# A change to a kernel

A Trainium2 kernel in raw Bass. Each change is traced through the code before it is run; then its result is given, and at the end why.

## The inputs

From the reference program:

~~~python
D_MODEL = 1024
BATCH = 1
SEQ = 256
DEPTH = 1
N_MEM = 256
EPS = 1e-6
NEG = -1e30
A_HEADS = 16
A_HEAD_DIM = 64
A_WIDTH = A_HEADS * A_HEAD_DIM
MOBA_BLOCK = 256
MOBA_TOPK = 3
MOBA_Q_CHUNK = 32
ROPE_THETA = 10000.0
B_HEADS = 8
B_KEY_DIM = 128
B_VAL_DIM = D_MODEL // B_HEADS
B_KEY_WIDTH = B_HEADS * B_KEY_DIM
B_VAL_WIDTH = B_HEADS * B_VAL_DIM
HGRN_CHUNK = 64
X_HEADS = 4
X_HEAD_DIM = D_MODEL // X_HEADS
FFN_HIDDEN = ((8 * D_MODEL + 3 * 256 - 1) // (3 * 256)) * 256
IN_WIDTHS = (A_WIDTH, A_WIDTH, A_WIDTH, B_KEY_WIDTH, B_KEY_WIDTH, B_VAL_WIDTH, B_VAL_WIDTH, D_MODEL, D_MODEL)
IN_WIDTH = A_WIDTH * 3 + B_KEY_WIDTH * 2 + B_VAL_WIDTH * 2 + D_MODEL * 2
DEPTH_2 = 2
CTX_LEN = 256
GRID_W = 64
N_MIXERS = 2
N_LAYERS_A = (DEPTH_2 + 1) // 2
N_LAYERS_B = DEPTH_2 // 2
BRANCH_WIDTH = D_MODEL
DA_HEAD_DIM = 64
DA_HEADS = BRANCH_WIDTH // (2 * DA_HEAD_DIM)
DA_QK_WIDTH = DA_HEADS * 2 * DA_HEAD_DIM
DA_IN_WIDTH = 2 * DA_QK_WIDTH + 2 * BRANCH_WIDTH
def setup_inputs(seed=0):
    out = dict(first_inputs(seed))
    for name, value in second_inputs(seed + 1).items():
        if name != "x":
            out[name + "_2"] = value
    return out
def setup_inputs(seed=0):
    import zlib
    import numpy as np
    out = dict(_drawn_inputs(seed))
    spreads = {}
    factors = {'norm_mix_g': 5.298,
     'hgrn_lb_logits': 2.695,
     'hgrn_norm_g': 7.691,
     'norm_x_g': 8.0,
     'norm_mem_g': 8.0,
     'norm_ffn_g': 3.948,
     'final_norm_g': 2.808,
     'ada_b_2': 2.678,
     'post_g_2': 2.721,
     'a_subln_g_2': 3.35,
     'b_qk_g_2': 8.0}
    for name, (base, spread) in spreads.items():
        noise = np.random.default_rng([zlib.crc32(name.encode()), seed]).standard_normal(out[name].shape)
        drawn = base * np.exp(spread * noise) if base else spread * noise
        out[name] = __import__('jax').numpy.asarray(drawn.astype(out[name].dtype))
    for name, factor in factors.items():
        out[name] = (out[name] * factor).astype(out[name].dtype)
    return out
~~~

## The kernel

This version passes the check below. Parts that the changes do not touch are left out, as marked.

~~~python
import math
from contextlib import ExitStack
import numpy as np
import concourse.bass as bass
from concourse import mybir
F32 = mybir.dt.float32
F32R = mybir.dt.float32r
I32 = mybir.dt.int32
U32 = mybir.dt.uint32
ALU = mybir.AluOpType
ACT = mybir.ActivationFunctionType
AX_X = mybir.AxisListType.X
P = 128
T = 256
D = 1024
DT = D // P
EPS = 1e-6
NEG = -1e30
FFN = 2816
FT = FFN // P
A_HEADS, A_HD = 16, 64
B_HEADS = 8
X_HEADS, X_HD = 4, 256
DA_HEADS, DA_HD = 8, 64
GQ_HEADS, GQ_KV, GQ_HD = 8, 2, 128
# ... lines 26 to 43 left out
def program(nc, dram, out_dram):
    ctx = ExitStack()
    with ctx:
# ... lines 47 to 60 left out
        def slab(name, i, shape, dt=F32, extra=0):
            return place(name, [P] + shape, dt, slab0 + i * SLAB + extra)
# ... lines 63 to 69 left out
        rt = ms
# ... lines 71 to 76 left out
        tab2 = place("tab2", [P, 4, T], F32, hmask_at)
        cs1 = place("cs1", [P, 2, T])
        cols = place("cols", [P, NCOLS])
        ada = place("ada", [P, 48, 2])
# ... lines 81 to 88 left out
        Q, K = slab("Q", 3, [DT, T]), slab("K", 4, [DT, T])
        V = slab("V", 5, [2, D])
        qb, fb, og = slab("qb", 6, [DT, T]), slab("fb", 7, [DT, T]), slab("og", 9, [DT, T])
# ... lines 92 to 98 left out
        qk = [slab("qk0", 5, [2, 4, T]), slab("qk1", 12, [2, 4, T])]
        KX, VX = slab("KX", 13, [DT, T]), slab("VX", 0, [2, D])
        HH, HLo = slab("HH", 7, [DT, T], F32R), slab("HLo", 8, [DT, T], F32R)
        GH, GL = slab("GH", 1, [DT, T], F32R), slab("GL", 2, [DT, T], F32R)
        hres = slab("hres", 3, [DT, T])
        NH, NL = slab("NH", 5, [DT, T], F32R), slab("NL", 6, [DT, T], F32R)
        QX = slab("QX", 7, [DT, T])
# ... lines 106 to 123 stand in the diff
        sc_bank = [psum("score0"), psum("score1")]
        pt_bank, o_bank, sum_bank = psum("pt_bank"), psum("o_bank"), psum("sum_bank")
        hg_banks = [(sc_bank[0], sc_bank[1]), (pt_bank, o_bank)]
        def sem(name):
            return ctx.enter_context(nc.semaphore(name))
# ... lines 129 to 151 left out
        transposed, pt_ready, pv_done, heads_out = (sem(n) for n in ("transposed", "pt_ready", "pv_done", "heads_out"))
        gates_ready = sem("gates_ready")
        hg_qk, hg_scored, hg_taken, hg_att, hg_pv, hg_out = (sem(n) for n in
# ... lines 155 to 163 left out
        steps = []
        tiles = []
        n_lin = [0]
        n_split = [0]
        n_ada = [0]
# ... lines 169 to 174 stand in the diff
                k = 0
                while k < kts and part != 1:
                    n = min(DT, kts - k)
                    tile = {"stage": stage, "t": tt, "k": k, "n": n, "kind": kind, "i": len(tiles)}
                    if kind == "split":
                        tile["s"] = n_split[0]
                        n_split[0] += 1
                    else:
                        tile["a"] = n_ada[0]
                        n_ada[0] += 1
                    tiles.append(tile)
                    pieces.append(tile)
                    k += n
            g = n_lin[0]
            n_lin[0] += 1
            stage_last[stage] = g
            slot = len(rot_uses)
            if evac[0] == "silu":
                rot_uses.append(("lin", g + 1))
                n_gate[0] += 1
            elif evac[0] == "zgate":
                n_z[0] += 1
                rot_uses.append(("z", n_z[0]))
            if part == 0:
                n_half[0] += 1
            pos = n_split[0]
            s = {"g": g, "pieces": pieces, "feat": feat, "op": op, "w": width, "evac": evac, "part": part,
                 "t": t, "stage": stage, "pos": pos, "kind": kind, "kts": kts, "half": n_half[0],
                 "slot": slot, "z": n_z[0], "gate": n_gate[0], "first_slot": None if feat or kind != "split" else (pos - 2) % HL}
            assert feat or (pos % 2 == 0)
# ... lines 205 to 211 stand in the diff
            n = n_norm[0]
            n_norm[0] += 1
            return {"n": n, "inv": 1.0 / n_in, "w": W}
        def new_sq(N, k, src, tts, K):
# ... lines 216 to 219 left out
        def sq_step(N, k, src, K=DT, after=None):
            s = new_sq(N, k, src, N["w"] // P, K)
            s["after"] = after
            s["pos"] = n_split[0]
            steps.append(("sq", s))
        def rt_step(N):
            steps.append(("rt", {"N": N, "n": N["n"], "tts": N["w"] // P}))
        def bc_step(N):
            N["r"] = n_bc[0]
            n_bc[0] += 1
            steps.append(("bc", {"N": N, "n": N["n"], "r": N["r"], "tts": N["w"] // P, "w": N["w"]}))
        def bc_with(N):
            lin_s = steps[-1][1]
            bc_step(N)
            lin_s["bc"] = steps.pop()[1]
        def gain_step(k, src, gain, H, L, after=None):
# ... lines 236 to 239 left out
        def shift_step(N, layer, st, src, H, L):
            first = n_op[0]
            n_op[0] += DT
            n_hi[0] += DT
            steps.append(("shift", {"N": N, "layer": layer, "st": st, "src": src, "H": H, "L": L, "op0": first,
                                    "hi0": n_hi[0] - DT, "u0": n_u[0], "pos": n_split[0]}))
            n_u[0] += DT
        def post_step(N, layer, st, y, res, k):
            n_res[0] += 1
            steps.append(("post", {"N": N, "layer": layer, "st": st, "y": y, "res": res, "k": k, "res_n": n_res[0]}))
            return n_res[0]
        lin_sq = [None]
        n_norm, n_sq, n_bc, n_op, n_hi, n_u, n_res, n_gate, n_half = ([0] for _ in range(9))
        units = []
        combos = []
        groups = []
        n_rope = [0]
        def rope_step(dst, halves, cos, sin, after_g=None, after_res=None):
            steps.append(("rope", {"r": n_rope[0], "dst": dst, "half": halves, "cos": cos, "sin": sin,
                                   "after_g": after_g, "after_res": after_res, "slot": len(rot_uses)}))
            n_rope[0] += 1
            rot_uses.append(("rope", n_rope[0]))
        def ada_some(k):
            for _ in range(k):
                if n_ada[0] < 48:
                    lin_step("ada", n_ada[0], DT, True, None, 2, "ada", "ada")
        def attention(new_units, fill):
            todo = []
            for cb in new_units:
                cb["c"] = len(combos)
                combos.append(cb)
                for u in cb["units"]:
                    u["u"] = len(units)
                    u["c"] = cb["c"]
                    units.append(u)
                cb["pvo"], cb["g0"] = len(pvs), len(groups)
                if cb["pv"]:
                    cb["o"] = len(pvs)
                    pvs.append(cb)
                    if cb["last"]:
                        cb["grp"] = len(groups)
                        groups.append(cb)
                todo.append(cb)
            for u in todo[0]["units"]:
                steps.append(("score_mm", u))
                steps.append(("score_exp", u))
            prev = None
            for j, cb in enumerate(todo):
                steps.append(("pscale", cb))
                nxt = todo[j + 1]["units"] if j + 1 < len(todo) else []
                for u in nxt:
                    steps.append(("score_mm", u))
                if prev is not None and prev["pv"]:
                    steps.append(("values", prev))
                fill()
                steps.append(("transp", cb))
                for u in nxt:
                    steps.append(("score_exp", u))
                if prev is not None and prev["pv"]:
                    steps.append(("values_out", prev))
                prev = cb
            steps.append(("values", prev))
            steps.append(("values_out", prev))
        pvs = []
        NX = new_norm(D, T)
        ops = []
# ... lines 306 to 311 left out
        def feat8(stage, op, evac, width=T, kts=DT, fill=None):
            for t in range(8):
                lin_step(stage, t, kts, True, op, width, evac)
                if fill:
                    fill(t)
# ... lines 317 to 339 left out
        def head_a(h):
# ... lines 341 to 346 left out
            vh = [V[:, i, h * 64:h * 64 + 64] for i in range(2)]
# ... lines 348 to 362 left out
        attention([head_a(h) for h in range(A_HEADS)], fill_w)
# ... lines 364 to 374 left out
        g_br_attn = stage_last["br_attn"]
        ops = []
        for k in range(DT):
            gain_step(k, memT[:, k, :], "norm_mem", MH[:, k, :], ML[:, k, :])
            ops.append(n_op[0])
        MW = operand(MH, ML, ops=ops)
        kv = [("k_x", t, ("R", KX, NM), True) for t in range(8)] + [("v_x", t, ("tok", VX, t, NM), False) for t in range(0, 8, 2)]
# ... lines 382 to 409 stand in the diff
            n_op[0] += 1
# ... lines 411 to 435 stand in the diff
            for dv in range(2):
                for kt in range(2):
                    pv.append((dv * 256, 256, VX[:, kt, h * 256 + dv * 128:h * 256 + dv * 128 + 128],
                               (kt * 256, 256), kt == 0, kt == 1))
            return {"units": [u], "blocks": [(0, 0), (128, 256), (256, 128), (384, 384)], "out": (0, 128), "pv": pv,
# ... lines 441 to 470 stand in the diff
            lin_step("q_2", t, DT, True, W2, 2 * T, ("act", Q2))
            if t:
                rope_step(Q2[:, t - 1, 0:T], 32, tab2[:, 0, :], tab2[:, 1, :], n_lin[0] - 2)
        for t in range(8):
            lin_step("k_2", t, DT, True, W2, 2 * T, ("act", K2))
            rope_step(K2[:, t - 1, 0:T] if t else Q2[:, 7, 0:T], 32, tab2[:, 0, :], tab2[:, 1, :], n_lin[0] - 2)
# ... lines 477 to 482 left out
        def head_da(h):
            made = []
            vh = [V2[:, i, h * 128:h * 128 + 128] for i in range(4)]
            for part in range(3):
                us = []
                for s in range(2):
                    qq = Q2[64 * s:64 * s + 64, h, :]
                    kk_ = K2[64 * s:64 * s + 64, h, :]
                    if part < 2:
                        segs = [(0, 512, None)]
                        mm = [(0, 512, qq[:, part * 128:part * 128 + 128], kk_, True, True)]
                    else:
                        segs = [(0, 256, None), (256, 256, None)]
                        mm = [(i * 256, 256, qq[:, 256 + i * 128:384 + i * 128], kk_[:, 256:512], True, True)
                              for i in range(2)]
                    us.append({"segs": segs, "scale": DA_HD ** -0.5, "rt": None, "mm": mm, "need_g": stage_last["v_2"],
# ... lines 499 to 581 stand in the diff
            made = []
            for part in range(2):
                u = {"segs": [(0, 512, None)], "scale": GQ_HD ** -0.5, "need_g": stage_last["v_3"], "need_rope": roped_3,
                     "rt": rt[:, q_norms[h]["n"], part:part + 1],
# ... lines 586 to 595 stand in the diff
        heads_3 = len(groups)
        feat8("z_3", W3x, ("zgate", QB, BH, BL))
        NZ = new_norm(D, T)
        for t in range(8):
            lin_step("w_out1", t, DT, True, operand(BH, BL), T, ("act", YB))
            sq_step(NZ, t, YB[:, t, :], DT, ("g", n_lin[0] - 1))
        rt_step(NZ)
        bc_step(NZ)
        for k in range(DT):
            last_res = post_step(NZ, 1, 0, YB[:, k, :], X2, k)
        splits = [t for t in tiles if t["kind"] == "split"]
# ... lines 607 to 612 stand in the diff
                s["i"] = s["N"]["rti"] = seen_rt
                seen_rt += 1
            seen_bc += kind == "bc" or "bc" in s
            seen_c += kind == "transp"
            s["combos"] = seen_c
# ... lines 618 to 624 stand in the diff
                uses = len(range(b, g + 1, NLIN))
                if uses:
                    eng.wait_ge(lin_out[b], uses)
        def lin_done(eng, s):
            if s["kind"] == "ada":
                eng.wait_ge(ada_used, s["pieces"][0]["a"] + 1)
            elif s["part"] == 0:
                eng.wait_ge(half_done, s["half"])
            else:
                eng.wait_ge(w_used, s["pos"])
        def source_ready(eng, after, first):
            if after is None:
                eng.wait_ge(x_in, 16)
            elif after == "mem":
# ... lines 639 to 646 stand in the diff
                eng.wait_ge(res_ready, after[1])
            elif after[0] == "heads":
                eng.wait_ge(heads_out, after[1])
        def half_views(i):
            grp, r = divmod(i, ROUNDS)
# ... lines 652 to 658 left out
        def landed(eng, tile):
            eng.wait_ge(w_landed[tile["i"] % RAW], 16 * (tile["i"] // RAW + 1))
        def rot_free(eng, slot):
            if slot >= 2:
                kind, n = rot_uses[slot - 2]
                if kind == "rope":
                    eng.wait_ge(roped, n)
                elif kind == "z":
                    eng.wait_ge(gate_used, n)
                else:
                    eng.wait_ge(lin_out[n % NLIN], n // NLIN + 1)
        block = ctx.enter_context(nc.Block())
        @block.sync
        def _(sp):
            sp.dma_start(cols[:, :], dram["cols"]).then_inc(cols_in, 16)
            sp.dma_start(xT[:, :, :], dram["xT"]).then_inc(x_in, 16)
            for name, dst in (("positions", rot[:, 0, 0:T].bitcast(I32)), ("ident", ident[:, :]),
                              ("ones", ones[:, :]), ("causal", causal[:, :]), ("hmask", hmask[:, :, :])):
                sp.dma_start(dst, dram[name]).then_inc(const_in, 16)
# ... lines 678 to 687 left out
                sp.dma_start(raw[:, i % RAW, 0:n], dram[tile["stage"]][tile["t"], :, tile["k"] * P:tile["k"] * P + n])\
# ... lines 689 to 692 left out
            sp.dma_start(out_dram, X2[:, :, :]).then_inc(stored, 16)
            sp.wait_ge(stored, 16)
        @block.tensor
        def _(pe):
# ... lines 697 to 706 left out
            def products(s):
# ... lines 708 to 720 left out
                if s["stage"] in ("br_attn", "wo_x"):
                    pe.wait_ge(heads_out, s["groups"])
# ... lines 723 to 729 left out
                H, L, wide = op["H"], op["L"], op["wide"]
# ... lines 731 to 740 left out
                for tile in s["pieces"]:
# ... lines 742 to 746 left out
                    for k in range(tile["n"]):
# ... lines 748 to 751 left out
                        if new:
                            pe.wait_ge(op_ready, op["ops"][kk])
# ... lines 754 to 774 left out
            def sq(s):
# ... lines 776 to 796 left out
            def score(u):
                i = u["u"]
                if i >= 2:
                    pe.wait_ge(exped, i - 1)
                if i == A_HEADS:
# ... lines 802 to 808 stand in the diff
            def transp(cb):
                c = cb["c"]
                pe.wait_ge(probs_ready, c + 1)
                if c:
                    pe.wait_ge(pt_ready, c)
                src = probs[:, cb["units"][-1]["u"] % 4, :]
# ... lines 815 to 817 left out
            def values(cb):
                pe.wait_ge(pt_ready, cb["c"] + 1)
                if cb["first"] and cb["g0"]:
                    pe.wait_ge(heads_out, cb["g0"])
# ... lines 822 to 826 left out
            def hform(s):
                i, r = s["i"], s["r"]
                pe.wait_ge(hg_qk, i + 1)
# ... lines 830 to 833 left out
                else:
                    pe.wait_ge(heads_out, att_a_groups)
                if s["grp"] == 1 and r == 1:
                    pe.wait_ge(hg_out, 2)
                banks = hg_banks[i % 2]
                for h in range(4):
                    hh = 4 * s["grp"] + h
                    qv = qk[i % 2][:, 0, h, :]
                    kv_ = kh[:, hh, :] if r < 2 else qk[i % 2][:, 1, h, :]
# ... lines 843 to 851 left out
            def hvalues(s):
                grp = s["grp"]
                after_lin(pe, stage_last["g_b"])
                pe.wait_ge(hg_taken, (grp + 1) * (LEVELS + 2))
# ... lines 856 to 872 left out
        def _(pool):
            nc.gpsimd.memset(mhalf[:, :], -0.5).then_inc(pool_const, 1)
            pool.wait_ge(pool_const, 1)
            for kind, s in steps:
# ... lines 877 to 885 left out
                if kind == "load_again":
                    pool.wait_ge(hg_out, 4)
                    pool.dma_start(hres[:, :, :], dram["xT"]).then_inc(x_again, 16)
                    pool.dma_start(tab2[:, :, :], dram["tab2"]).then_inc(tab_in, 16)
                if kind == "load_ctx":
                    pool.wait_ge(w_used, w_out_pos)
                    pool.dma_start(XC[:, :, :], dram["ctxT"]).then_inc(ctx_in, 16)
                if kind == "hform" and s["r"] >= 2:
                    i, r = s["i"], s["r"]
                    pool.wait_ge(hg_dec, s["grp"] * LEVELS + r - 1)
                    pool.wait_ge(hg_scored, i - 1)
                    half, _f, Bv, _q, kv_, _qd, kd = half_views(i)
                    w = 2 * half if i < 4 else half
                    nc.gpsimd.tensor_tensor(kd[:, :, 0:w], kv_[:, :, 0:w], Bv[:, :, 0:w], ALU.mult).then_inc(hg_k, 1)
        @block.scalar
        def _(act):
# ... lines 902 to 908 left out
            def split(upto, stream):
# ... lines 910 to 929 left out
            def square(s, src, W):
# ... lines 931 to 933 left out
                dst = sqr[:, m % 2, 0:W]
                if len(src.shape) == 3:
                    dst = dst.rearrange("p (h t) -> p h t", h=src.shape[1])
                scal.activation(dst, src, ACT.Square).then_inc(sq_ready, 1)
            def sq(s):
                source_ready(act, s["after"], s["k"] == 0)
                square(s, s["src"], s["N"]["w"])
            def linear(s):
# ... lines 942 to 947 left out
                elif ev[0] == "tok":
# ... lines 949 to 953 left out
                    else:
                        n = ev[3]["n"]
                        act.wait_ge(rt_ready, ev[3]["rti"] + 1)
                        for tt in range(2):
                            ins = scal.activation(ev[1][:, tt, cs], bank[:, tt * 2 * P:(tt + 1) * 2 * P], ACT.Copy,
                                                  scale=rt[:, n, tt:tt + 1])
# ... lines 960 to 968 left out
                elif ev[0] == "qk3":
                    lin_done(act, s)
                    square(s["sq"], bank[:, 0:W], W)
                    scal.activation(ev[1][:, t, 0:W], bank[:, 0:W], ACT.Copy, scale=col(*ev[2])).then_inc(free, 1)
# ... lines 973 to 978 left out
            def gain(s):
# ... lines 980 to 983 left out
                scal.activation(s["H"], s["src"], ACT.Copy, scale=col(s["gain"], s["k"])).then_inc(op_hi, 1)
            def shift(s):
                if s["pos"]:
                    act.wait_ge(w_used, s["pos"])
                for k in range(DT):
                    act.wait_ge(u_ready, s["u0"] + k + 1)
                    scal.activation(s["H"][:, s["st"], k, :], probs[:, k % 2, 0:T], ACT.Identity,
                                    bias=ada[:, 24 * s["layer"] + k, s["st"]:s["st"] + 1]).then_inc(op_hi, 1)
            def rope(s):
# ... lines 993 to 1002 left out
            def score(u):
# ... lines 1004 to 1007 left out
                for j, (c0, w, mask) in enumerate(u["segs"]):
                    dst = probs[:, i % 4, c0:c0 + w]
                    ins = scal.activation(dst, dst if mask is not None else sc_bank[i % 2][:, c0:c0 + w], ACT.Exp,
                                          bias=stat[:, 0, i % 4, j:j + 1],
                                          scale=u["scale"] if u["rt"] is None else stat[:, 3, i % 4, 0:1],
                                          accum_out=stat[:, 1, i % 4, j:j + 1])
                ins.then_inc(exped, 1)
            def transp(cb):
# ... lines 1016 to 1018 left out
                for src, dst, cs in cb["copies"]:
                    src = pt_bank[:, src]
                    if cs is not None:
                        dst = dst[:, cb["c"] % 2, cs]
                    else:
                        src = src.rearrange("p (a n) -> p a n", a=dst.shape[1])
                    scal.copy(dst, src).then_inc(pt_ready, 1)
            def hvalues(s):
                for j in range(2):
                    act.wait_ge(hg_pv, 2 * s["grp"] + j + 1)
                    a = 4 * s["grp"] + 2 * j
                    scal.copy(qb[:, a:a + 2, :], sc_bank[j][:, :].rearrange("p (h t) -> p h t", h=2))\
                        .then_inc(hg_out, 1)
# ... lines 1032 to 1038 left out
                        pos += tile["kind"] == "split"
# ... lines 1040 to 1045 left out
        def _(dve):
# ... lines 1047 to 1053 left out
            def split(upto, stream):
# ... lines 1055 to 1066 left out
            def setup(s):
                dve.wait_ge(const_in, 80)
                vec.tensor_scalar(lamt[:, 5:6], col("subln"), 1.0 - LAM_INIT, None, ALU.mult)
                chain(vec.tensor_copy(cs1[:, 0, :], rot[:, 0, 0:T].bitcast(I32)))
                chain(vec.tensor_scalar(rot[:, 1, 0:T], cs1[:, 0, :], col("invfreq"), None, ALU.mult))
                for j, shift in ((0, 0.25), (1, 0.0)):
                    ang, turns, dst = rot[:, 1, 0:T], rot[:, 1, T:2 * T], cs1[:, j, :]
# ... lines 1074 to 1080 left out
                    chain(vec.tensor_scalar(dst, dst, PI_F, -PI_F, ALU.min, ALU.max)) if j == 0 else \
                        vec.tensor_scalar(dst, dst, PI_F, -PI_F, ALU.min, ALU.max).then_inc(tables, 1)
# ... lines 1083 to 1096 left out
                vec.tensor_scalar(lamt[:, 4:5], lamt[:, 4:5], -LAM_INIT, None, ALU.add).then_inc(tables, 1)
            def two_parts(H, L, src):
                chain(vec.tensor_copy(H, src))
                return vec.tensor_sub(L, src, H.bitcast(F32))
            def r_of(N, w):
# ... lines 1102 to 1107 stand in the diff
                bank = lin[g % NLIN]
                free = lin_out[g % NLIN]
                if ev[0] in ("act", "tok", "qk3"):
                    return
                lin_done(dve, s)
                if ev == "ada":
                    vec.tensor_scalar(ada[:, t, :], bank[:, 0:2], col("ada_b", t), None, ALU.add).then_inc(free, 1)
                elif ev[0] == "R":
                    vec.tensor_mul(ev[1][:, t, :], bank[:, 0:W], r_of(ev[2], W)).then_inc(free, 1)
                elif ev[0] == "silu":
                    rot_free(dve, s["slot"])
                    vec.tensor_mul(rot[:, s["slot"] % 2, 0:W], bank[:, 0:W], r_of(ev[2], W)).then_inc(free, 1)
                elif ev[0] == "up":
# ... lines 1121 to 1124 left out
                    two_parts(FH[:, t, :], FL[:, t, :], r).then_inc(free, 1)
                elif ev[0] == "zgate":
                    O_, H, L = ev[1:]
# ... lines 1128 to 1130 left out
                    two_parts(H[:, t, :], L[:, t, :], r).then_inc(gate_used, 1)
# ... lines 1132 to 1146 left out
            def bc(s):
                N, w = s["N"], s["tts"]
                dve.wait_ge(rt_ready, N["rti"] + 1)
# ... lines 1150 to 1163 left out
            def gain(s):
                dve.wait_ge(op_hi, s["hi"])
                vec.scalar_tensor_tensor(s["L"], s["src"], col(s["gain"], s["k"]), s["H"].bitcast(F32), ALU.mult,
                                         ALU.subtract).then_inc(op_ready, 1)
            def shift(s):
                r = r_of(s["N"], T)
                j0, st = 24 * s["layer"], s["st"]
# ... lines 1171 to 1178 left out
                for k in range(DT + 1):
                    if k < DT:
                        if k >= 2:
                            dve.wait_ge(op_ready, s["op0"] + k - 1)
                        vec.scalar_tensor_tensor(probs[:, k % 2, 0:T], s["src"][:, k, :], coef[:, 0, k:k + 1], r,
                                                 ALU.mult, ALU.mult).then_inc(u_ready, 1)
                    if k:
                        j = k - 1
                        dve.wait_ge(op_hi, s["hi0"] + k)
                        vec.scalar_tensor_tensor(s["L"][:, st, j, :], probs[:, j % 2, 0:T], ada[:, j0 + j, st:st + 1],
                                                 s["H"][:, st, j, :].bitcast(F32), ALU.add, ALU.subtract)\
# ... lines 1190 to 1196 stand in the diff
                    if s["res_n"] > 1:
                        dve.wait_ge(res_ready, s["res_n"] - 1)
                    dve.wait_ge(transposed, s["combos"])
                    chain(vec.tensor_mul(coef[:, 1, :], ada[:, j0 + 16:j0 + 24, st], colr(f"post{s['layer']}")))
                u = probs[:, 2 + k % 2, 0:T]
                chain(vec.scalar_tensor_tensor(u, s["y"], coef[:, 1, k:k + 1], r, ALU.mult, ALU.mult))
                vec.tensor_add(s["res"][:, k, :], s["res"][:, k, :], u).then_inc(res_ready, 1)
            def final(s):
                k = s["k"]
                if k == 0:
                    after_lin(dve, stage_last["ffn_out"])
                vec.scalar_tensor_tensor(X2[:, k, :], hres[:, k, :], col("final", k), r_of(s["N"], T), ALU.mult,
                                         ALU.mult).then_inc(res_ready, 1)
            def headn(s):
                w = s["N"]["w"]
                r = r_of(s["N"], w)
                if s["gain"] is None:
# ... lines 1214 to 1220 stand in the diff
            def hgate(s):
                pr = s["pr"]
                r = r_of(s["N"], 512)
                dve.wait_ge(hg_out, 4)
                for j in range(2):
                    h = 2 * pr + j
                    ins = vec.scalar_tensor_tensor(qb[:, h, :], qb[:, h, :], col("hgrn", h), r[:, j * T:(j + 1) * T],
# ... lines 1228 to 1231 left out
                two_parts(HH[:, two, :], HLo[:, two, :], qb[:, two, :]).then_inc(op_ready, 1)
            def rope(s):
# ... lines 1234 to 1237 left out
                vec.tensor_mul(s["dst"], s["dst"], s["cos"])
                chain(vec.tensor_mul(r, r, s["sin"]))
                vec.tensor_add(s["dst"], s["dst"], r).then_inc(roped, 1)
            def score(u):
# ... lines 1242 to 1245 left out
                for j, (c0, w, mask) in enumerate(u["segs"]):
                    src = sc_bank[i % 2][:, c0:c0 + w]
# ... lines 1248 to 1256 left out
                if u["rt"] is None:
                    vec.tensor_scalar(m, m, -u["scale"], None, ALU.mult).then_inc(maxed, 1)
                else:
                    dve.wait_ge(rt_ready, seen_rt_q)
                    vec.tensor_scalar(stat[:, 3, i % 4, 0:1], u["rt"], u["scale"], None, ALU.mult)
                    vec.tensor_scalar(m, m, -u["scale"], u["rt"], ALU.mult, ALU.mult).then_inc(maxed, 1)
# ... lines 1263 to 1283 left out
            def values(cb):
# ... lines 1285 to 1288 left out
                if ev[0] == "split":
# ... lines 1290 to 1294 left out
                    ins.then_inc(heads_out, 1)
                else:
                    vec.tensor_copy(ev[1], o_bank[:, 0:ev[2]]).then_inc(heads_out, 1)
            def hprep(s):
# ... lines 1299 to 1304 left out
            def hform(s):
                i, r, grp = s["i"], s["r"], s["grp"]
# ... lines 1307 to 1309 left out
                if i == 1:
                    after_lin(dve, g_br_attn)
                sc = P ** -0.5
                if r == 0:
# ... lines 1314 to 1319 stand in the diff
                half, Fv, Bv, qv, kv_, qd, _kd = half_views(i)
                lo = 0 if i < 4 or r == 1 else half
                vec.scalar_tensor_tensor(qd[:, :, lo:2 * half], qv[:, :, lo:2 * half], sc, Fv[:, :, lo:2 * half],
                                         ALU.mult, ALU.mult).then_inc(hg_qk, 1)
# ... lines 1324 to 1331 left out
                dve.wait_ge(hg_qk, i + 1)
                vec.tensor_mul(Fv[:, :, half:2 * half], Fv[:, :, half:2 * half], end1).then_inc(hg_dec, 1)
                dve.wait_ge(hg_dec, grp * LEVELS + r)
            def htake(s):
                i, r, grp = s["i"], s["r"], s["grp"]
# ... lines 1337 to 1351 left out
                                                  banks[j][:, :].rearrange("p (a n) -> p a n", n=P))
                    else:
                        ins = vec.tensor_copy(probs[:, 2, 2 * j * P:(2 * j + 2) * P].rearrange("p (a n) -> p a n", n=P),
                                              banks[j][:, :].rearrange("p (a n) -> p a n", n=2 * P)[:, :, 0:P])
# ... lines 1356 to 1362 stand in the diff
                    for tile in s["pieces"]:
                        split(pos + LOOK, tile["i"])
                        pos += tile["kind"] == "split"
                        stream = tile["i"] + 1
                else:
                    split(pos + LOOK, stream)
# ... lines 1369 to 1375 left out
def constants():
# ... lines 1377 to 1387 left out
    tok = np.arange(T)
# ... lines 1389 to 1431 left out
    arrays["ada"] = np.concatenate([tiled(a["ada_w_2"][i]) for i in range(2)])
# ... lines 1433 to 1440 left out
~~~

## The check

Each version is built for the chip and then run in the instruction-level simulator with its race detector on. The run must end, and the outputs must be finite and agree with the reference within bounds. A version can fail by a data race, a semaphore race, a deadlock, NaN or inf, wrong values, a read of memory that it has not written, or a refusal by the build. The simulator fills memory that was never written with NaN and refuses most reads of bytes that still belong to an earlier tile.

## Change 1, to the kernel above

~~~diff
--- before.py
+++ after.py
@@ -106,18 +106,18 @@
         CH, CL = slab("CH", 8, [DT, T], F32R), slab("CL", 9, [DT, T], F32R)
         FH, FL = slab("FH", 7, [FT, T], F32R), slab("FL", 10, [FT, T], F32R)
         X2, XC = slab("X2", 0, [DT, T]), slab("XC", 1, [DT, T])
-        WH, WL = slab("WH", 6, [2, DT, T], F32R), slab("WL", 8, [2, DT, T], F32R)
-        wideT = slab("wideT", 4, [2, 4, 512])
-        Q2, K2 = slab("Q2", 10, [DT, 2 * T]), slab("K2", 12, [DT, 2 * T])
-        V2 = slab("V2", 2, [4, D])
-        ZH, ZL = slab("ZH", 12, [DT, 2 * T], F32R), slab("ZL", 2, [DT, 2 * T], F32R)
-        Y2 = slab("Y2", 6, [DT, 2 * T])
+        WH, WL = slab("WH", 12, [2, DT, T], F32R), slab("WL", 3, [2, DT, T], F32R)
+        wideT = [slab("wideT0", 2, [4, 512]), slab("wideT1", 5, [4, 512])]
+        Q2, K2 = slab("Q2", 10, [DT, 2 * T]), slab("K2", 8, [DT, 2 * T])
+        V2 = slab("V2", 6, [4, D])
+        ZH, ZL = slab("ZH", 8, [DT, 2 * T], F32R), slab("ZL", 6, [DT, 2 * T], F32R)
+        Y2 = slab("Y2", 12, [DT, 2 * T])
         QB = slab("QB", 10, [DT, T])
         KB = slab("KB", 11, [GQ_KV, 2 * T])
         VB = slab("VB", 11, [4, GQ_KV * GQ_HD], F32, SLAB // 2)
-        BH, BL = slab("BH", 12, [DT, T], F32R), slab("BL", 13, [DT, T], F32R)
-        YB = slab("YB", 6, [DT, T])
-        W3H, W3L = slab("W3H", 2, [2, DT, T], F32R), slab("W3L", 8, [2, DT, T], F32R)
+        BH, BL = slab("BH", 8, [DT, T], F32R), slab("BL", 9, [DT, T], F32R)
+        YB = slab("YB", 12, [DT, T])
+        W3H, W3L = slab("W3H", 6, [2, DT, T], F32R), slab("W3L", 3, [2, DT, T], F32R)
         def psum(name):
             return ctx.enter_context(nc.psum_tensor(name, [P, 512], F32))
         lin = [psum(f"lin{i}") for i in range(NLIN)]
@@ -169,6 +169,12 @@
         n_z = [0]
         rot_uses = []
         stage_last = {}
+        lin_of = {}
+        pending = []
+        defer = [False]
+        def evac_pending():
+            while pending:
+                steps.append(("evac", pending.pop(0)))
         def lin_step(stage, t, kts, feat, op, width, evac, kind="split", part=None):
             pieces = []
             for tt in ([t] if feat else [t, t + 1]):
@@ -205,7 +211,11 @@
             if evac[0] == "qk3":
                 s["sq"] = new_sq(evac[3], 0, None, width // P, 1)
                 lin_sq[0] = s["sq"]
+            s["later"] = defer[0]
             steps.append(("lin", s))
+            lin_of[stage, t] = g
+            if defer[0]:
+                pending.append(s)
         def operand(H, L, wide=False, ops=None):
             return {"H": H, "L": L, "wide": wide, "ops": ops}
         def new_norm(n_in, W):
@@ -382,28 +392,37 @@
         ROUNDS = LEVELS + 2
         def hform(i):
             steps.append(("hform", {"grp": i // ROUNDS, "r": i % ROUNDS, "i": i}))
+        def hg_norm(pr):
+            N = new_norm(P, 512)
+            sq_step(N, 0, qb[:, 2 * pr:2 * pr + 2, :], 1, ("hg", 2 * (pr // 2) + 2))
+            hg_norms.append(N)
+            rt_step(N)
+        hg_norms = []
+        defer[0] = True
         hform(0)
         for i in range(2 * ROUNDS):
             if i + 1 < 2 * ROUNDS:
                 hform(i + 1)
+            steps.append(("htake", {"grp": i // ROUNDS, "r": i % ROUNDS, "i": i}))
+            evac_pending()
             if kv:
                 n, t, ev, feat = kv.pop(0)
                 lin_step(n, t, DT, feat, MW, T, ev)
                 if n == "k_x" and t == 0:
                     bc_with(NM)
+                ada_some(1)
             else:
                 ada_some(2)
-            steps.append(("htake", {"grp": i // ROUNDS, "r": i % ROUNDS, "i": i}))
             if i % ROUNDS == ROUNDS - 1:
                 steps.append(("hvalues", {"grp": i // ROUNDS}))
+            if i in (ROUNDS, ROUNDS + 1):
+                hg_norm(i - ROUNDS)
+        evac_pending()
+        defer[0] = False
         steps.append(("load_again", {}))
-        hg_norms = []
-        for pr in range(4):
-            N = new_norm(P, 512)
-            sq_step(N, 0, qb[:, 2 * pr:2 * pr + 2, :], 1, "hg")
-            hg_norms.append(N)
-            rt_step(N)
-            ada_some(1)
+        hg_norm(2)
+        hg_norm(3)
+        ada_some(6)
         ops = []
         for pr, N in enumerate(hg_norms):
             bc_step(N)
@@ -411,25 +430,31 @@
             steps.append(("hgate", {"N": N, "pr": pr}))
             ops += [n_op[0]] * 2
         feat8("br_hgrn", operand(HH, HLo, ops=ops), ("gate_b", None))
-        def residual(stage, op, kts, gain, H, L, W2=None):
+        def residual(stage, op, kts, gain, H, L, beside=None):
             N = new_norm(D, T)
             ops = []
             for t in range(8):
                 lin_step(stage, t, kts, True, op, T, ("add", hres))
-                sq_step(N, t, hres[:, t, :], DT, ("g", n_lin[0] - 1))
+                if t == 0 and beside:
+                    beside()
+                sq_step(N, t, hres[:, t, :], DT, ("g", lin_of[stage, t]))
                 if gain:
                     gain_step(t, hres[:, t, :], gain, H[:, t, :], L[:, t, :], ("g", n_lin[0] - 1))
                     ops.append(n_op[0])
             rt_step(N)
+            ada_some(3 if gain else 0)
             return N, operand(H, L, ops=ops) if gain else None
         N3, op3 = residual("w_out", operand(GH, GL), DT, "norm_x", NH, NL)
         steps.append(("load_ctx", {}))
-        for t in range(8):
-            lin_step("q_x", t, DT, True, op3, T, ("R", QX, N3))
-            if t == 0:
-                bc_with(N3)
+        q_todo = list(range(8))
+        def q_x():
+            lin_step("q_x", q_todo.pop(0), DT, True, op3, T, ("R", QX, N3))
+        q_x()
+        bc_with(N3)
+        for _ in range(3):
+            q_x()
         def head_x(h):
-            u = {"segs": [(0, 256, None), (256, 256, None)], "scale": X_HD ** -0.5, "rt": None, "need_g": stage_last["q_x"],
+            u = {"segs": [(0, 256, None), (256, 256, None)], "scale": X_HD ** -0.5, "rt": None, "need_q": 2 * h + 1,
                  "mm": [(s * 256, 256, QX[:, 2 * h + k, s * 128:s * 128 + 128], KX[:, 2 * h + k, :], k == 0, k == 1)
                         for s in range(2) for k in range(2)]}
             pv = []
@@ -441,30 +466,40 @@
                     "copies": [(slice(0, 512), probsT, slice(0, 512))], "first": True, "last": True,
                     "evac": ("split", [(CH[:, 2 * h + dv, :], CL[:, 2 * h + dv, :], slice(dv * 256, dv * 256 + 256))
                                        for dv in range(2)])}
-        attention([head_x(h) for h in range(X_HEADS)], lambda: ada_some(3))
+        def fill_x():
+            if q_todo:
+                q_x()
+                q_x()
+                ada_some(1)
+            else:
+                ada_some(5)
+        attention([head_x(h) for h in range(X_HEADS)], fill_x)
         N4, op4 = residual("wo_x", operand(CH, CL), DT, "norm_ffn", NH, NL)
         for t in range(FT):
             lin_step("gate", t, DT, True, op4, T, ("silu", None, N4))
             if t == 0:
                 bc_with(N4)
             lin_step("up", t, DT, True, op4, T, ("up", None, N4))
-        N5, _ = residual("ffn_out", operand(FH, FL), FT, None, None, None)
+        ada_some(48)
+        g_ada = stage_last["ada"]
+        NP = [new_norm(D, T), new_norm(D, T)]
+        for k in range(DT):
+            sq_step(NP[1], k, XC[:, k, :], DT, "ctx")
+        rt_step(NP[1])
+        ops_c = []
+        def ctx_norm():
+            bc_step(NP[1])
+            shift_step(NP[1], 0, 1, XC, WH, WL)
+            ops_c.extend(n_op[0] - DT + k + 1 for k in range(DT))
+        N5, _ = residual("ffn_out", operand(FH, FL), FT, None, None, None, ctx_norm)
         bc_step(N5)
-        NP = [new_norm(D, T), new_norm(D, T)]
         for k in range(DT):
             n_res[0] += 1
             steps.append(("final", {"N": N5, "k": k, "res_n": n_res[0]}))
             sq_step(NP[0], k, X2[:, k, :], DT, ("res", n_res[0]))
         rt_step(NP[0])
-        ada_some(48)
-        g_ada = stage_last["ada"]
-        for k in range(DT):
-            sq_step(NP[1], k, XC[:, k, :], DT, "ctx")
-        rt_step(NP[1])
-        ops = []
-        for st, src in ((0, X2), (1, XC)):
-            bc_step(NP[st])
-            shift_step(NP[st], 0, st, src, WH, WL)
+        bc_step(NP[0])
+        shift_step(NP[0], 0, 0, X2, WH, WL)
         ops2 = [n_op[0] - DT + k + 1 for k in range(DT)]
         W2 = operand(WH, WL, True, ops2)
         for t in range(8):
@@ -499,83 +534,103 @@
                                "need_rope": roped_2})
                 if part < 2:
                     blocks = [(kt * 128, kt * 128) for kt in range(4)]
-                    copies = [(slice(0, 512), wideT[:, h % 2, :, part * 128:part * 128 + 128], None)]
+                    copies = [(slice(0, 512), wideT[h % 2][:, :, part * 128:part * 128 + 128], None)]
                 else:
                     blocks = [(0, 0), (128, 256), (256, 128), (384, 384)]
-                    copies = [(slice(0, 512), wideT[:, h % 2, 2:4, 256:512], None)]
+                    copies = [(slice(0, 512), wideT[h % 2][:, 2:4, 256:512], None)]
                 pv = []
                 if part == 2:
                     for n, kt in enumerate((2, 3, 0, 1)):
                         w = 512 if kt >= 2 else 256
-                        pv.append((0, w, vh[kt], wideT[:, h % 2, kt, 0:w], n == 0, n == 3))
+                        pv.append((0, w, vh[kt], wideT[h % 2][:, kt, 0:w], n == 0, n == 3))
                 made.append({"units": us, "blocks": blocks, "out": (0, 128), "pv": pv, "copies": copies, "head": h,
                              "first": True, "last": True, "evac": ("copy", Q2[:, h, :], 512)})
             return made
-        attention([c for h in range(DA_HEADS) for c in head_da(h)], lambda: None)
-        heads_2 = len(groups)
+        heads_before = len(groups)
         sub = []
-        for h in range(DA_HEADS):
+        fills = [0]
+        def sub_norm(h):
             N = new_norm(P, 512)
             sub.append(N)
-            sq_step(N, 0, Q2[:, h, :], 1, ("heads", heads_2 - DA_HEADS + h + 1))
+            sq_step(N, 0, Q2[:, h, :], 1, ("heads", heads_before + 3 * h + 3))
             rt_step(N)
         def sub_apply(h):
             bc_step(sub[h])
             n_res[0] += 1
-            steps.append(("headn", {"N": sub[h], "dst": Q2[:, h, :], "gain": ("subln", 0), "res_n": n_res[0]}))
+            steps.append(("headn", {"N": sub[h], "dst": Q2[:, h, :], "gain": ("subln", 0), "res_n": n_res[0],
+                                    "heads": heads_before + 3 * h + 3}))
+        def fill_da():
+            h, part = divmod(fills[0], 3)
+            fills[0] += 1
+            if part == 1 and h >= 1:
+                sub_norm(h - 1)
+            if part == 2 and h >= 1:
+                sub_apply(h - 1)
+        attention([c for h in range(DA_HEADS) for c in head_da(h)], fill_da)
+        sub_norm(DA_HEADS - 1)
         for t in range(8):
-            sub_apply(t)
             lin_step("z_2", t, DT, True, W2, 2 * T, ("zgate", Q2, ZH, ZL))
-        feat8("w_out0", operand(ZH, ZL), ("act", Y2), 2 * T)
-        NY = [new_norm(D, T), new_norm(D, T)]
-        for st in range(2):
-            for k in range(DT):
-                sq_step(NY[st], k, Y2[:, k, st * T:(st + 1) * T], DT, ("g", n_lin[0] - 1))
-            rt_step(NY[st])
+            if t == 0:
+                sub_apply(DA_HEADS - 1)
+        NY = new_norm(D, 2 * T)
+        for t in range(8):
+            lin_step("w_out0", t, DT, True, operand(ZH, ZL), 2 * T, ("act", Y2))
+            sq_step(NY, t, Y2[:, t, :], DT, ("g", n_lin[0] - 1))
+        rt_step(NY)
         NQ = [new_norm(D, T), new_norm(D, T)]
         ops3 = []
-        for st in range(2):
+        def add_y(st, ks):
             res = XC if st else X2
-            bc_step(NY[st])
-            for k in range(DT):
-                r = post_step(NY[st], 0, st, Y2[:, k, st * T:(st + 1) * T], res, k)
+            for k in ks:
+                r = post_step(NY, 0, st, Y2[:, k, st * T:(st + 1) * T], res, k)
                 sq_step(NQ[st], k, res[:, k, :], DT, ("res", r))
-            rt_step(NQ[st])
+            if ks[-1] == DT - 1:
+                rt_step(NQ[st])
+        def norm_q(st):
             bc_step(NQ[st])
-            shift_step(NQ[st], 1, st, res, W3H, W3L)
+            shift_step(NQ[st], 1, st, XC if st else X2, W3H, W3L)
             ops3.append([n_op[0] - DT + k + 1 for k in range(DT)])
+        bc_step(NY)
+        add_y(0, range(DT))
+        norm_q(0)
         W3x = operand(W3H, W3L, False, ops3[0])
-        W3 = operand(W3H, W3L, True, ops3[1])
         q_norms = [new_norm(P, T) for _ in range(GQ_HEADS)]
         k_norms = [new_norm(P, 2 * T) for _ in range(GQ_KV)]
+        late = None
+        def finish(late):
+            if late is None:
+                return
+            steps.append(("sqmm", late["sq"]))
+            rt_step(late["N"])
+            if late["t"] is not None:
+                rope_step(QB[:, late["t"], :], 64, tab2[:, 2, :], tab2[:, 3, :], late["g"])
         def q_tile(t):
             lin_step("q_3", t, DT, True, W3x, T, ("qk3", QB, ("qk_g", 0), q_norms[t]))
-            return steps[-1][1]["sq"], q_norms[t], n_lin[0] - 1
+            finish(late)
+            return {"sq": lin_sq[0], "N": q_norms[t], "g": n_lin[0] - 1, "t": t}
+        for t in range(2):
+            late = q_tile(t)
+        finish(late)
         late = None
-        def finish(late):
-            steps.append(("sqmm", late[0]))
-            rt_step(late[1])
-            if late[2] is not None:
-                rope_step(QB[:, late[0]["t"], :], 64, tab2[:, 2, :], tab2[:, 3, :], late[2])
-        for t in range(GQ_HEADS):
-            now = q_tile(t)
-            now[0]["t"] = t
-            if late:
-                finish(late)
-            late = now
+        add_y(1, range(DT))
+        norm_q(1)
+        W3 = operand(W3H, W3L, True, ops3[1])
+        for t in range(2, 6):
+            late = q_tile(t)
         for t in range(GQ_KV):
             lin_step("k_3", t, DT, True, W3, 2 * T, ("qk3", KB, ("qk_g", 1), k_norms[t]))
             finish(late)
-            late = (lin_sq[0], k_norms[t], None)
-        for part in range(2):
-            lin_step("v_3", 0, DT, False, W3, 2 * T, ("tok", VB, 0, None), "split", part)
-            if part == 0:
-                finish(late)
+            late = {"sq": lin_sq[0], "N": k_norms[t], "t": None}
+        for t in range(6, 8):
+            late = q_tile(t)
+        finish(late)
         for t in range(GQ_KV):
             bc_step(k_norms[t])
             n_res[0] += 1
             steps.append(("headn", {"N": k_norms[t], "dst": KB[:, t, :], "gain": None, "res_n": n_res[0]}))
             rope_step(KB[:, t, 0:T], 64, tab2[:, 2, :], tab2[:, 3, :], None, n_res[0])
+        for part in range(2):
+            lin_step("v_3", 0, DT, False, W3, 2 * T, ("tok", VB, 0, None), "split", part)
         roped_3 = n_rope[0]
         def head_gq(h):
             kv_ = h // (GQ_HEADS // GQ_KV)
@@ -586,10 +641,10 @@
                      "mm": [(0, 512, QB[:, h, part * 128:part * 128 + 128], KB[:, kv_, :], True, True)]}
                 pv = []
                 if part == 1:
-                    pv = [(0, 256, VB[:, kt, kv_ * 128:kv_ * 128 + 128], wideT[:, h % 2, kt, 0:256], kt == 0, kt == 3)
+                    pv = [(0, 256, VB[:, kt, kv_ * 128:kv_ * 128 + 128], wideT[h % 2][:, kt, 0:256], kt == 0, kt == 3)
                           for kt in range(4)]
                 made.append({"units": [u], "blocks": [(kt * 128, kt * 128) for kt in range(4)], "out": (0, 128),
-                             "pv": pv, "copies": [(slice(0, 512), wideT[:, h % 2, :, part * 128:part * 128 + 128], None)],
+                             "pv": pv, "copies": [(slice(0, 512), wideT[h % 2][:, :, part * 128:part * 128 + 128], None)],
                              "head": h, "first": True, "last": True, "evac": ("copy", QB[:, h, :], T)})
             return made
         attention([c for h in range(GQ_HEADS) for c in head_gq(h)], lambda: None)
@@ -607,6 +662,8 @@
         assert n_norm[0] <= 40
         done_groups = seen_rt = seen_bc = seen_c = 0
         for kind, s in steps:
+            if kind == "evac":
+                continue
             if kind in ("sq", "sqmm", "bc") or "bc" in s:
                 (s["bc"] if "bc" in s else s).update(n_rt=seen_rt, n_bc=seen_bc)
             if kind == "rt":
@@ -618,7 +675,7 @@
             s["groups"] = done_groups
             if kind == "values_out" and s["last"]:
                 done_groups += 1
-        seen_rt_q = q_norms[-1]["rti"] + 1
+        seen_rt_q = max(n["rti"] for n in q_norms + k_norms) + 1
         w_out_pos = max(s["pos"] for k, s in steps if k == "lin" and s["stage"] == "w_out")
         def after_lin(eng, g):
             for b in range(NLIN):
@@ -639,8 +696,8 @@
                 eng.wait_ge(mem_in, 16)
             elif after == "ctx":
                 eng.wait_ge(ctx_in, 16)
-            elif after == "hg":
-                eng.wait_ge(hg_out, 4)
+            elif after[0] == "hg":
+                eng.wait_ge(hg_out, after[1])
             elif after[0] == "g":
                 after_lin(eng, after[1])
             elif after[0] == "res":
@@ -802,7 +859,7 @@
                     pe.wait_ge(hg_out, 4)
                 if "need_rope" in u:
                     pe.wait_ge(roped, u["need_rope"])
-                after_lin(pe, u["need_g"])
+                after_lin(pe, lin_of["q_x", u["need_q"]] if "need_q" in u else u["need_g"])
                 for c0, w, q_, k_, st, sp_ in u["mm"]:
                     last = nc.tensor.matmul(sc_bank[i % 2][:, c0:c0 + w], q_, k_, start=st, stop=sp_)
                 last.then_inc(scored, 1)
@@ -1102,6 +1159,9 @@
                 dve.wait_ge(rstd_ready, N["r"] + 1)
                 return rstd[:, N["r"] % 2, 0:w]
             def linear(s):
+                if not s["later"]:
+                    evacuate(s)
+            def evacuate(s):
                 if "bc" in s:
                     bc(s["bc"])
                 g, ev, t, W = s["g"], s["evac"], s["t"], s["w"]
@@ -1190,7 +1250,7 @@
                             .then_inc(op_ready, 1)
             def post(s):
                 k, st = s["k"], s["st"]
-                r = r_of(s["N"], T)
+                r = r_of(s["N"], s["N"]["w"])[:, st * T:(st + 1) * T]
                 if k == 0:
                     after_lin(dve, stage_last["w_out1" if s["layer"] else "w_out0"])
                     j0 = 24 * s["layer"]
@@ -1214,7 +1274,7 @@
                     after_lin(dve, stage_last["k_3"])
                     vec.tensor_mul(s["dst"], s["dst"], r).then_inc(res_ready, 1)
                 else:
-                    dve.wait_ge(heads_out, heads_2)
+                    dve.wait_ge(heads_out, s["heads"])
                     vec.scalar_tensor_tensor(s["dst"], s["dst"], lamt[:, 5:6], r, ALU.mult, ALU.mult)\
                         .then_inc(res_ready, 1)
                 dve.wait_ge(res_ready, s["res_n"])
@@ -1314,6 +1374,7 @@
                     vec.tensor_scalar(qk[i % 2][:, 0, :, :], qb[:, hs, :], sc, None, ALU.mult).then_inc(hg_qk, 1)
                     if i:
                         dve.wait_ge(hg_k, key_rounds(i))
+                        dve.wait_ge(hg_qk, i)
                     chain(vec.tensor_copy(decF[:, :, :], fb[:, hs, :]))
                     chain(vec.memset(decB[:, :, :], 1.0))
                     return
@@ -1356,7 +1417,7 @@
                 ins.then_inc(hg_taken, 1)
             do = {"setup": setup, "lin": linear, "rt": rt_, "bc": bc, "cosr": cosr, "gain": gain, "shift": shift,
                   "post": post, "final": final, "headn": headn, "hgate": hgate, "score_exp": score, "pscale": prob,
-                  "values_out": values, "rope": rope, "hprep": hprep, "hform": hform, "htake": htake}
+                  "values_out": values, "rope": rope, "hprep": hprep, "hform": hform, "htake": htake, "evac": evacuate}
             pos = stream = 0
             for kind, s in steps:
                 if kind == "lin":
~~~

### Trace

1. Hunks in order.
- Slabs: WH moves to 12, WL to 3, K2 to 8, V2 to 6, ZH to 8, ZL to 6, Y2/YB to 12, BH/BL to 8/9, W3H to 6, W3L to 3. wideT becomes a list over slabs 2 and 5.
- `lin_of`, `pending`, `defer`: a new step kind "evac" carries a deferred evacuation.
- HGRN loop: htake precedes the linear, two of the pair norms enter the loop, and ada tiles are redistributed.
- `residual`: gains `beside`, `lin_of[stage, t]` and ada steps after its norm.
- q_x: four tiles come before attention and four in fills, with waits by `need_q`.
- Context norm and shift move beside ffn_out tile 0.
- DA: wideT indexing changes; sub-norms and applies run in fills, with waits `heads_before + 3 * h + 3`.
- w_out0 gets one norm of width 512. The layer-1 order, q_3/k_3/v_3 order and `finish` change.
- Engine code: "evac" is skipped in numbering, `after[0] == "hg"`, `need_q`, `evacuate`, the slice in post, `s["heads"]`, and one more hg_qk wait.

2. Do the new slabs overlap live data? One slab is 8 rows of 256 fp32, 8 KiB per partition. FH covers 7 to 9.75 and FL 10 to 12.75. The context shift runs while ffn_out reads both, and writes `s["H"][:, st, k, :]` with st=1: slab 13 for WH and slab 4 for WL. Neither is in FH, FL, hres (3), X2 (0) or XC (1). The st=0 half uses slabs 12 and 3, FL's tail and hres. It follows `final`, whose `after_lin(dve, stage_last["ffn_out"])` covers the FL reads, and the ACT writes wait on u_ready from that later DVE work. The hres squares precede N5's rstd, which `final` consumes. No overlap there.

3. Q2 (10–11), K2 (8–9) and V2 (6–7) replace FH/FL and NL. They are written from W2 products, after ffn_out. wideT1 on slab 5 replaces NH, last read by gate/up. ZH over K2 and ZL over V2 are written by z_2 evacuations. Those wait through lin_done on a product issued after every DA attention matmul, and the Trainium skill states that MATMULs start and complete in program order.

4. Deferred evacuation: trip i=0 issues htake, drains nothing, then issues lin k_x 0 with the bc attached, and an ada linear. Trip 1 drains both after its htake. DVE's `linear` returns early when `s["later"]` is set, and "evac" runs the same body, the bc included. The final `evac_pending()` drains the rest. v_x entries return in `evacuate` because they are "tok", which ACT handles at its lin step. How the other engines' loops treat an unknown kind stands in left-out lines.

5. hg_norm(0) and hg_norm(1) come at i=ROUNDS and ROUNDS+1. Their square waits are `2 * (pr // 2) + 2` = 2, which hvalues of group 0 reaches with its two ACT copies, issued at i=ROUNDS-1. Pairs 2 and 3 wait for 4, after group 1's hvalues. Both counts are reachable.

6. q_x: tiles 0 to 3 precede attention. Heads 0 and 1 need tiles 1 and 3. Fill 0 issues 4 and 5 ahead of head 2's score_mm in trip 1, which needs 5. Fill 1 issues 6 and 7 before head 3's, which needs 7. `lin_of` is read when PE code is emitted, so every key exists. Slabs 5, 6 (operand), 7 (QX) and 8, 9 (CH, CL) are distinct.

7. DA heads: does `heads_before + 3 * h + 3` agree with the increments on heads_out? In `attention`, a combo joins groups only inside `if cb["pv"]:`, as `if cb["last"]: ... groups.append(cb)`. In head_da, `pv = []` stays empty unless `if part == 2`. Each head makes three combos but only one group. Inside the loop, the "values" and "values_out" steps are likewise conditional on `prev["pv"]`. The evacuation `("copy", Q2[:, h, :], 512)` runs `vec.tensor_copy(ev[1], o_bank[:, 0:ev[2]]).then_inc(heads_out, 1)`: one increment per head.

8. Check against the removed lines: `heads_2 - DA_HEADS + h + 1`, with heads_2 taken after attention, is heads_before + h + 1. With B for heads_before, head h is complete at B+h+1. The new waits ask for B+3 at h=0, B+6 at h=1 and B+24 at h=7. The full DA attention brings heads_out only to B+8.

9. Run the fills. Fill 0 to 3: (h, part) = (0,0), (0,1), (0,2), (1,0), all empty. Trip 3 issues "values" for combo 2 (head 0, part 2) and, after its fill, its values_out, so heads_out can reach B+1. Fill 4 is (1,1) and calls sub_norm(0): a "sq" step with after ("heads", B+3). ACT's `sq` calls `source_ready(act, ...)`, which runs `eng.wait_ge(heads_out, after[1])`, that is B+3.

10. Can the count reach B+3 while ACT waits? B+2 needs head 1's values, from combo 5. Those need pt_ready, raised by ACT's `scal.copy(dst, src).then_inc(pt_ready, 1)` in transp for combos 4 and 5. Both transp steps follow fill 4 on ACT's queue: trip 4 appends "transp" after `fill()`. The wait is in ACT's own stream, so the copies are never issued. PE then stalls in values on pt_ready, and DVE stalls on the missing square work.

11. Is the wait possibly satisfied by a larger earlier total? heads_before is len(groups) at that point, one per value evacuation of the earlier attentions. The pre-change wait used that same base and was exact. The "split" branch shows a single `ins.then_inc(heads_out, 1)` after left-out lines, so no surplus is visible.

12. Even were ACT to pass, `headn` on DVE waits on `s["heads"]`, the same B+3h+3. For h=7 that is B+24, while DA and the eight GQ heads together supply B+16. No schedule meets it.

13. Remaining places, briefly. In post, r_of(NY, 512) sliced by st picks the 256 columns of that stream, matching `Y2[:, k, st * T:(st + 1) * T]`. NY, NQ[0] and NQ[1] take three consecutive rstd turns over two slots. NQ[1]'s bc reuses NY's slot only after add_y(1) has issued its posts. `finish` closes over `late`, which is set to None before q_tile is first called. seen_rt_q takes the maximum over q and k norms, all of which come before GQ attention. No second fault shows.

14. Weighing: the slab moves, deferred evacuations and q_x interleaving close on printed lines up to the DA attention. The head count there is three times the increments available, and it blocks ACT in the fill of head 1, part 1, on every schedule. The forecast is a hang: ACT waits for heads_out of B+3 while PE waits for ACT's probability copies.

Verdict before the run: it deadlocks (chance of passing: 2 in 100).

### Result

The version deadlocked.

~~~text
DeadlockException: Deadlock detected!
simulate(): machine quiescent with 18 timeline(s) still parked — deadlock:
  core 0 I-10910: parked on SemWait { wait: SyncWait { sync_type: semaphore, id: 127, ant_name: Some("ms_ready"), wait_mode: sem_ge_imm, wait_value: Some(12), wait_reg: None }, receive_overhead_ns: 35 }
  core 0 I-12708: parked on SemWait { wait: SyncWait { sync_type: semaphore, id: 150, ant_name: Some("heads_out"), wait_mode: sem_ge_imm, wait_value: Some(15), wait_reg: None }, receive_overhead_ns: 4 }
  core 0 I-16215: parked on SemWait { wait: SyncWait { sync_type: semaphore, id: 126, ant_name: Some("sq_used"), wait_mode: sem_ge_imm, wait_value: Some(61), wait_reg: None }, receive_overhead_ns: 7 }
[cut]
~~~

## Trying a fix

Steps 7 to 12 found this fault. The heads_out wait for 15 is step 9's B+3, so B is 12; ms_ready 12 and sq_used 61 likely belong to the stalled norm. Both waits need one count per head: heads_before + h + 1. The message is cut.

~~~diff
--- before.py
+++ after.py
@@ -553,5 +553,5 @@
             N = new_norm(P, 512)
             sub.append(N)
-            sq_step(N, 0, Q2[:, h, :], 1, ("heads", heads_before + 3 * h + 3))
+            sq_step(N, 0, Q2[:, h, :], 1, ("heads", heads_before + h + 1))
             rt_step(N)
         def sub_apply(h):
@@ -559,5 +559,5 @@
             n_res[0] += 1
             steps.append(("headn", {"N": sub[h], "dst": Q2[:, h, :], "gain": ("subln", 0), "res_n": n_res[0],
-                                    "heads": heads_before + 3 * h + 3}))
+                                    "heads": heads_before + h + 1}))
         def fill_da():
             h, part = divmod(fills[0], 3)
~~~

Head h-1 gives its increment in values_out of trip 3h, and its square is queued in trip 3h+1, so both waits can now be met by earlier work on every queue. The risk is a second fault behind the deadlock: norms inside the DA attention, some of the moved slabs and the new layer-1 order run here for the first time. The printed lines show no conflict, but several waits there are left out. Chance of passing: 77 in 100.

The patched version passed the check.

The run confirms the count of one per head and shows no second fault; the patched version was not run on a chip. The patch cures the fault and gives up nothing: the norms stay in the fills, and both waits still cover the head they read. Linking ms_ready and sq_used to the stalled norm was a guess at left-out lines, which no run tests. The moved slabs and the layer-1 order passed only together.

## Why change 1 failed

The rule comes from the code: a wait may not need an increment that stands behind it on the same queue or that depends on work queued behind it there, nor more increments than the semaphore receives. Before the change, the squares and `headn` steps were queued after the whole DA attention, and their waits were taken from `heads_2`, the length of groups itself, so every increment they counted was ahead of them. A chip would hang too (not run): the Trainium skill's page "Debugging Trainium Hangs" lists unsatisfiable semaphore waits as a cause.

The trace in hindsight. The forecast of a hang was right. Steps 7 to 9 decided it, with what step 10 says of ACT's own queue.

Step 10 is false in "PE then stalls in values on pt_ready": the fill's sq step comes first, and `transp` for combo 5 already waits with `pe.wait_ge(pt_ready, c)` before that head's values. Step 14 likely carries the slip on in "PE waits for ACT's probability copies": PE likely stops earlier, at that sq step, whose PE lines are left out. Step 13 is false in "`finish` closes over `late`": `finish(late)` takes it as a parameter; `q_tile` closes over it.

Step 2 took the slab size, and steps 4 and 11 part of their reasoning, from left-out lines. The patched version's pass supports the conclusions of steps 2 to 6 and 13 on the simulator.

To carry over. When a wait is moved ahead of other work on its queue, count the increments that its semaphore really receives (here one per head, not one per part), and check that none of those it needs stands behind the wait on that queue or depends on work queued behind it there.
